# A change to a kernel

A Trainium2 kernel in raw Bass. Each change is traced through the code before it is run; then its result is given, and at the end why.

## The inputs

From the reference program:

~~~python
D_MODEL = 1024
BATCH = 1
SEQ = 256
DEPTH = 1
DEC_BATCH = 8
DEC_SEQ = 1
PAST_LEN = 1024
PAGE_SIZE = 128
CONV_WIDTH = D_MODEL // 4
CONV_K = 3
ATTN_HEAD_DIM = 64
ATTN_HEADS = (D_MODEL - CONV_WIDTH) // ATTN_HEAD_DIM
ATTN_WIDTH = ATTN_HEADS * ATTN_HEAD_DIM
D_MIX = CONV_WIDTH + ATTN_WIDTH
D_IN_PROJ = 3 * CONV_WIDTH + 3 * ATTN_WIDTH
DILATED_PATTERNS = ((128, 1), (512, 4), (2048, 16))
WINDOW_MAX = max(w for w, _ in DILATED_PATTERNS)
ATTN_SCALE = 1.0 / math.sqrt(ATTN_HEAD_DIM)
N_BUCKETS = 32
MAX_DISTANCE = WINDOW_MAX
MEM_TOKENS = 256
MEM_HEADS = 4
MEM_HEAD_DIM = D_MODEL // MEM_HEADS
MEM_WIDTH = MEM_HEADS * MEM_HEAD_DIM
MEM_SCALE = 1.0 / math.sqrt(MEM_HEAD_DIM)
N_EXPERTS = 32
TOP_K = 4
D_FF = D_MODEL
SWIGLU_LIMIT = 7.0
SWIGLU_ALPHA = 1.702
EXPERT_BLOCK = 128
LN_EPS = 1e-5
DEEPNORM_ALPHA = (2 * DEPTH) ** 0.25
DEEPNORM_BETA = (8 * DEPTH) ** -0.25
NEG_INF = -1e30
kernel_name = 'hymba_conv_dilated_attn_moe_decoder_step'
~~~

The reference program's inputs, by name, type and shape:

~~~text
x_prompt: float32 [1, 256, 1024]
x_sample: float32 [8, 1, 1024]
mem_prompt: float32 [1, 256, 1024]
cache_win_k: float32 [1, 8, 1024, 12, 64]
cache_win_v: float32 [1, 8, 1024, 12, 64]
state_conv: float32 [1, 8, 2, 256]
cache_mem_k: float32 [1, 8, 256, 4, 256]
cache_mem_v: float32 [1, 8, 256, 4, 256]
rel_bias_table: float32 [32, 12]
w_in: float32 [1, 1024, 3072]
w_conv: float32 [1, 3, 256]
w_out: float32 [1, 1024, 1024]
ln1_g: float32 [1, 1024]
ln1_b: float32 [1, 1024]
w_mem_q: float32 [1, 1024, 1024]
w_mem_k: float32 [1, 1024, 1024]
w_mem_v: float32 [1, 1024, 1024]
w_mem_o: float32 [1, 1024, 1024]
ln2_g: float32 [1, 1024]
ln2_b: float32 [1, 1024]
w_router: float32 [1, 1024, 32]
b_router: float32 [1, 32]
w_gate_up: float32 [1, 32, 1024, 2048]
b_gate_up: float32 [1, 32, 2048]
w_down: float32 [1, 32, 1024, 1024]
b_down: float32 [1, 32, 1024]
ln3_g: float32 [1, 1024]
ln3_b: float32 [1, 1024]
~~~

## The kernel

This version passes the check below. Parts that the changes do not touch are left out, as marked.

~~~python
import math
from contextlib import ExitStack
import numpy as np
import concourse.bass as bass
from concourse import mybir
F32 = mybir.dt.float32
BF16 = mybir.dt.bfloat16
F32R = mybir.dt.float32r
I32 = mybir.dt.int32
ALU = mybir.AluOpType
ACT = mybir.ActivationFunctionType
AX = mybir.AxisListType
P = 128
D = 1024
DC = D // P
NP_ = 256
NS = 8
T = NP_ + NS
TCH = [(0, P), (P, P), (2 * P, NS)]
CW = 256
H = 12
E = 64
AW = H * E
# ... lines 24 to 26 left out
MT = 256
NX = 32
# ... lines 29 to 35 left out
RING = 12
SHIFTS = 16
# ... lines 38 to 44 left out
GB0, GC0, HH0, Q0, K0, V0 = 0, 2, 4, 6, 12, 18
# ... lines 46 to 76 left out
        at[k] = (off, v.shape[1])
        off += v.shape[1]
    return np.concatenate(list(parts.values()), 1).astype(np.float32), at
# ... lines 80 to 86 stand in the diff
    s += [("wout", i) for i in range(4)] + [("wmq", i) for i in range(4)]
    for i in MEM_PAIRS:
        s += [("mqb", i), ("mk", 2 * i), ("mk", 2 * i + 1)]
    s += [("mv", b) for b in range(NS)] + [("wmo", i) for i in range(4)]
    return s
# ... lines 92 to 97 stand in the diff
ROUND = 4 * PER_EXPERT
def decoder_layer(nc, x_prompt, x_sample, mem_prompt, cache_win_k, cache_win_v, state_conv, cache_mem_k,
                  cache_mem_v, rel_bias_table, w_in, w_conv, w_out, ln1_g, ln1_b, w_mem_q, w_mem_k, w_mem_v,
                  w_mem_o, ln2_g, ln2_b, w_router, b_router, w_gate_up, b_gate_up, w_down, b_down, ln3_g,
                  ln3_b, const, y_prompt, y_sample, o_wk, o_wv, o_conv, o_mk, o_mv, o_sk, o_sv, o_sconv):
    ctx = ExitStack()
# ... lines 104 to 117 stand in the diff
        psf = ps[:, :, :].rearrange("p b n -> p (b n)")
        scratch_bias = nc.dram_tensor("scratch_bias", [H, SHIFTS, 384], F32, kind="Internal").ap()
        scratch_q = nc.dram_tensor("scratch_q", [NS, AW], F32, kind="Internal").ap()
        scratch_mq = nc.dram_tensor("scratch_mq", [NS, D], F32, kind="Internal").ap()
        scratch_self = nc.dram_tensor("scratch_self", [NS, H], F32, kind="Internal").ap()
        top = [0]
        def region(n):
            a = top[0]
            top[0] += n
            return a
        def view(a, *dims):
            n = int(np.prod(dims))
            v = arena[:, a:a + n] if a < ARENA else late[:, a - ARENA:a - ARENA + n]
            if len(dims) == 2:
                return v.rearrange("p (a b) -> p a b", a=dims[0])
            if len(dims) == 3:
                return v.rearrange("p (a b c) -> p a b c", a=dims[0], b=dims[1])
            return v
        a_const = region(NCONST)
        cst = view(a_const, NCONST)
        def con(name):
            a, n = CONST_AT[name]
            return cst[:, a:a + n]
        ident = con("ident")
# ... lines 142 to 150 left out
        xT = view(a_xT, DC, T)
        a_xh = region(3 * D)
        xh = view(a_xh, 3, D)
        a_bgu = region(2 * D)
        bgu3 = view(a_bgu, D).bitcast(BF16)
        xs3 = view(a_bgu + D, D // 2).bitcast(BF16)
        a_proj = region(24 * T)
        proj = view(a_proj, 24, T)
        mqT = view(a_proj + Q0 * T, DC, T)
        ks_nat = view(a_proj, AW)
        vs_nat = view(a_proj + AW, AW)
        knat = view(a_proj + V0 * T, 2, AW)
        a_mix = region(DC * T)
        mixT = view(a_mix, DC, T)
        a_memT = region(DC * MT)
        memT = view(a_memT, DC, MT)
        memkT = view(a_memT, DC, MT)
        memk_nat = view(a_xh, 2, D)
        qs_nat = view(a_xh + 2 * D, D)
        a_ss = region(200)
        ssc = view(a_ss, 200)
        assert top[0] <= ARENA, (top[0], ARENA)
# ... lines 173 to 195 stand in the diff
        par = tiny(6 + 4 * DC)
        wc = par[:, 0:6].rearrange("p (k c) -> p k c", k=3)
        gcol, bcol = ([par[:, 6 + DC * (2 * i + j):6 + DC * (2 * i + j) + DC] for i in range(2)] for j in range(2))
        par_rows = view(a_xh + D + 384, P)
# ... lines 200 to 204 left out
        tab = tiny(H)
        tab8 = tiny(NS * H)
# ... lines 207 to 211 left out
        dself = tiny(H)
# ... lines 213 to 237 left out
        lgt, gtm, eqm, cum, posm, gat, rex = (view(m2 + 96 * i, 3, NX) for i in (0, 1, 2, 3, 5, 6, 7))
        msk = view(m2 + 384, 48).bitcast(BF16).rearrange("p (t e) -> p t e", t=3)
        lgTs = view(m2 + 768, T)
        top8 = view(m2 + 768 + T, 3, 8)
# ... lines 242 to 249 stand in the diff
        s_ident = sem("s_ident")
        s_x0 = sem("s_x0")
        s_par = sem("s_par")
# ... lines 253 to 258 left out
        s_zero = sem("s_zero")
        s_xT = sem("s_xT")
        s_xT_out = sem("s_xT_out")
        s_mT = sem("s_mT")
        s_mT_out = sem("s_mT_out")
        s_xhi = sem("s_xhi")
        s_xlo = sem("s_xlo")
        s_whi = sem("s_whi")
        s_wlo = sem("s_wlo")
        s_wused = sem("s_wused")
        s_bgu = sem("s_bgu")
        s_bcut = sem("s_bcut")
        s_brest = sem("s_brest")
# ... lines 272 to 275 left out
        s_bt = sem("s_bt")
        s_bt_out = sem("s_bt_out")
        s_bscr = sem("s_bscr")
# ... lines 279 to 284 stand in the diff
        s_ka = sem("s_ka")
        s_mr = sem("s_mr")
        s_alpha = sem("s_alpha")
        s_first = sem("s_first")
        s_yz = sem("s_yz")
        s_spread = sem("s_spread")
        s_conv = sem("s_conv")
        s_sc = sem("s_sc")
        s_nm = sem("s_nm")
        s_ex = sem("s_ex")
        s_pn = sem("s_pn")
# ... lines 296 to 299 left out
        s_kq = sem("s_kq")
# ... lines 301 to 315 left out
        s_selfd = sem("s_selfd")
# ... lines 317 to 361 left out
        def loads(n):
            return {"wk": 3, "wv": 3, "qb": 0, "mqb": 0}.get(STREAM[n][0], 1)
        def landed_at(n):
            return 16 * sum(loads(m) for m in range(n % RING, n + 1, RING))
        LBASE = [16 * sum(loads(m) for m in range(s, NPRE, RING)) for s in range(RING)]
        def arrived(eng, key):
            n = AT[key]
            if key[0] in ("qb", "mqb"):
                if key[0] == "qb":
                    eng.wait_ge(s_spread, 16 * (key[1] + 1))
                else:
                    eng.wait_ge(s_mq[key[1]], 16)
                return
            eng.wait_ge(landed[n % RING], landed_at(n))
        def slot(key):
            return ring[:, AT[key] % RING, :]
        def quarters(key):
            return slot(key).rearrange("p (k n) -> p k n", k=4)
        def halves(key):
            return slot(key).rearrange("p (k n) -> p k n", k=2)
        DENSE = ["win"] * 6 + ["wmv"] * 2 + ["wmk"] * 2 + ["wout"] * 2 + ["wmq"] * 2 + ["wmo"] * 2
        GROUP0 = {w: DENSE.index(w) for w in ("win", "wmv", "wmk", "wout", "wmq", "wmo")}
        TILE0 = {"win": 0, "wmv": 24, "wmk": 28, "wout": 32, "wmq": 40, "wmo": 48}
        def reader_done(eng, n):
            what, i = STREAM[n]
            if what == "xp":
                eng.wait_ge(s_xT, DC)
# ... lines 389 to 395 stand in the diff
                else:
                    per = 2 if what in ("wmv", "wmk") else 4
                    eng.wait_ge(s_dn, TILE0[what] + per * (i // 2 + 1))
            elif what == "qb":
                eng.wait_ge(s_kq, 2 * i + 2)
            elif what == "wk":
                eng.wait_ge(s_kr, i + 1)
            elif what == "mqb":
                by_dve, by_pool = ([o.index(b) for b in (2 * i, 2 * i + 1) if b in o] for o in (BY_DVE, BY_POOL))
                if by_dve:
                    eng.wait_ge(s_kr2, max(by_dve) + 1)
                if by_pool:
                    eng.wait_ge(s_kq, NS + max(by_pool) + 1)
            elif what == "mk":
                if i in BY_ACT:
                    eng.wait_ge(s_ka, BY_ACT.index(i) + 1)
                else:
                    summed = BY_DVE + tuple(b for b in BY_POOL if b not in BY_ACT)
                    eng.wait_ge(s_kr2, summed.index(i) + 1)
            else:
                eng.wait_ge(s_sav, i // 4 + 1 + (2 if what == "mv" else 0))
        def expert_slot(m):
            m %= ESLOTS
            return extra[m] if m < 4 else ring[:, (NPRE + m - 4) % RING, :]
        def expert_landed(m):
            m %= ESLOTS
            return landed_extra[m] if m < 4 else landed[(NPRE + m - 4) % RING]
# ... lines 423 to 428 stand in the diff
            if p % 4 == 3:
                eng.wait_ge(s_dn, p + 1)
            else:
                eng.wait_ge(s_wused, 3 * (p // 4) + p % 4 + 1)
        WPIECES = 2 * 12
# ... lines 434 to 439 left out
        def _(sp):
            sp.dma_start(ident, const[:, 0:P]).then_inc(s_ident, 16)
            for j in range(2):
# ... lines 443 to 445 left out
                if j == 0:
                    sp.dma_start(xh[0:NS, 2, :], x_sample.rearrange("b s d -> (b s) d")).then_inc(s_ident, 16)
            sp.dma_start(cst[:, P:NCONST], const[:, P:NCONST]).then_inc(s_const, 16)
            sp.dma_start(tab[0:NX, :], rel_bias_table).then_inc(s_const, 16)
            sp.dma_start(xh[0:2 * NS, 0, 0:CW], state_conv[0].rearrange("b k c -> (b k) c")).then_inc(s_const, 16)
            for n, (what, i) in enumerate(STREAM):
# ... lines 452 to 465 left out
                elif what in ("wk", "wv"):
# ... lines 467 to 471 left out
                    sp.dma_start(two[:, 1, 0:AW], c[896:PAST]).then_inc(done, 16)
# ... lines 473 to 475 left out
            def item_load(e0, m):
                e, i = e0 + m // PER_EXPERT, m % PER_EXPERT
                dst, done = expert_slot(m), expert_landed(m)
                if i < 8:
                    src = gate_rows[bass.ds(e, 1), i * P:(i + 1) * P, :].rearrange("a p n -> (a p) n")
                    sp.dma_start(dst, src).then_inc(done, 16)
                else:
                    src = down_rows[bass.ds(e, 1), (i - 8) * 2 * P:(i - 7) * 2 * P, :].rearrange(
                        "a (k p) n -> p (a k) n", p=P)
                    sp.dma_start(dst.rearrange("p (k n) -> p k n", k=2), src).then_inc(done, 16)
# ... lines 486 to 524 left out
            for t in (LORDER[1], LORDER[0], LORDER[2]):
# ... lines 526 to 529 left out
                if t < 2:
                    sp.dma_start(yp[:, t, :], yo[:, t, :]).then_inc(s_yst, 16)
                else:
                    sp.dma_start(y_sample.rearrange("b s d -> (b s) d"), yo[0:NS, 2, :]).then_inc(s_yst, 16)
# ... lines 534 to 538 left out
        def _(pool):
            nc.gpsimd.memset(tab[NX:NX + 1, :], 1.0).then_inc(s_zero, 1)
            pool.wait_ge(s_zero, 1)
            nc.gpsimd.memset(xs3, 0.0).then_inc(s_xz, 1)
            pool.wait_ge(s_xz, 1)
            pool.wait_ge(s_const, 48)
            nc.gpsimd.tensor_copy(tab8[0:NX + 1, :].rearrange("p (b h) -> p b h", b=NS),
                                  tab[0:NX + 1, :].unsqueeze(1).broadcast_to((NX + 1, NS, H))).then_inc(s_zero, 1)
            pool.dma_start(par_rows[0:6, :], w_conv[0].rearrange("k (c p) -> (k c) p", p=P)).then_inc(s_par, 16)
            for i, v in enumerate((ln1_g, ln1_b, ln2_g, ln2_b)):
                pool.dma_start(par_rows[6 + DC * i:6 + DC * i + DC, :], v[0].rearrange("(c p) -> c p", p=P)).then_inc(
                    s_par, 16)
            with nc.allow_non_contiguous_dma(reason="one router bias per row"):
                pool.dma_start(brc[0:NX, :], b_router[0].rearrange("(e a) -> e a", a=1)).then_inc(s_par, 16)
            for i in range(3):
                pool.dma_start(bgu_f[NX * i:NX * i + NX, :], b_gate_up[0]).then_inc(s_bgu, 16)
            pool.dma_start(o_sconv[0, :, 0, :], state_conv[0, :, 1, :]).then_inc(s_stored, 16)
# ... lines 556 to 561 stand in the diff
                dst = ring[:, n % RING, 0:2 * width].rearrange("p (b n) -> p b n", b=2)
                pool.dma_start(dst, src[2 * i:2 * i + 2].unsqueeze(0).broadcast_to((P, 2, width))).then_inc(
                    done, 16)
            def products(kq, kk, width, b):
                arrived(pool, (kq, b // 2))
                arrived(pool, (kk, b))
                q = slot((kq, b // 2))[:, (b % 2) * width:(b % 2 + 1) * width]
                k = halves((kk, b))[:, :, 0:width]
                nc.gpsimd.tensor_tensor(k, k, q.unsqueeze(1).broadcast_to((P, 2, width)), ALU.mult).then_inc(
                    s_kq, 1)
# ... lines 572 to 582 stand in the diff
            pool.dma_start(rows(o_wk), knat).then_inc(s_kvst, 16)
            pool.dma_start(flat(o_sk), ks_nat[0:NS, :]).then_inc(s_kvst, 16)
            pool.dma_start(flat(o_sv), vs_nat[0:NS, :]).then_inc(s_kvst, 16)
# ... lines 586 to 591 left out
            pool.wait_ge(s_selfd, 1)
            pool.dma_start(scratch_self, dself[0:NS, :]).then_inc(s_selfw, 16)
# ... lines 594 to 596 left out
                    s_selfw, 16)
            mrows = lambda o: o[0, 0].rearrange("m h e -> m (h e)").rearrange("(k p) n -> p k n", p=P)
# ... lines 599 to 605 stand in the diff
                spread("mqb", scratch_mq, D, i, s_mq[i])
            for b in BY_POOL:
                products("mqb", "mk", D, b)
# ... lines 609 to 611 left out
            pool.dma_start(g3[:, 0, :], ln3_g.broadcast_to((P, D))).then_inc(s_g3, 16)
            pool.dma_start(g3[:, 1, :], ln3_b.broadcast_to((P, D))).then_inc(s_g3, 16)
            pool.wait_ge(s_yz, 1)
            pool.dma_start(yb[0:NX], b_down[0].rearrange("e (h n) -> e h n", h=2)).then_inc(s_first, 16)
            for t in range(2):
                pool.wait_ge(s_x2b, t + 1)
                nc.gpsimd.tensor_tensor(x3[:, t, 2, :], rest[:, t, :], x3[:, t, 1, :], ALU.subtract).then_inc(s_x3, 1)
# ... lines 619 to 621 left out
            nc.gpsimd.tensor_tensor(y1, y1, g3[:, 0, :], ALU.mult).then_inc(s_y1, 1)
            pool.wait_ge(s_y1, 1)
            nc.gpsimd.tensor_tensor(y1, y1, g3[:, 1, :], ALU.add).then_inc(s_y1, 1)
        @block.scalar
# ... lines 626 to 636 stand in the diff
            def high_part(p):
                if p >= WPIECES:
                    return
                if p % 2 == 0:
                    arrived(act, ("win", p // 2))
                if p >= 2:
                    piece_used(act, p - 2)
                nc.scalar.copy(w_hi[p % 2], win_piece(p)).then_inc(s_whi, 1)
            high_part(0)
            for g in range(6):
                for p in range(4 * g, 4 * g + 4):
                    high_part(p + 1)
# ... lines 649 to 664 stand in the diff
                parts = ((0, 256), (256, 512)) if wide_ else ((0, 128), (128, 384))
                for c, (a, z) in enumerate(parts):
                    src = ps[:, 4 + b, a:z] if wide_ else lg[:, b, a:z]
                    nc.scalar.activation(lg[:, b, a:z], src, ACT.Exp, bias=nm[:, b, c:c + 1],
                                         accum_out=sm[:, b, c:c + 1]).then_inc(s_ex, 1)
            def pt_out(h, n):
# ... lines 671 to 673 left out
                nc.scalar.copy(pt[:, h % 2, 0:n], ps[:, 6, 0:n]).then_inc(s_pt_out, 1)
            def av_out(h):
                act.wait_ge(s_av, h + 1)
                r = E * (h % 2)
                nc.scalar.copy(mixT[r:r + E, 2 + h // 2, 0:NP_], ps[r:r + E, 7, 0:NP_]).then_inc(s_av_out, 1)
            for step in range(H + 2):
# ... lines 680 to 686 left out
                if f is not None and f % 2 == 1:
                    g = f // 2
                    for m in range(2):
                        n = 24 + 2 * g + m
                        dst = (memv if g < 2 else memk_nat)[:, m, 512 * (g % 2):512 * (g % 2) + 512]
                        dense_out(n, dst, 512)
            def sample_exp(k, n, own_score):
# ... lines 694 to 696 left out
                if own_score:
                    nc.scalar.activation(es[0:n, 256:257], ssm[0:n, 0:1], ACT.Exp,
                                         bias=ssm[0:n, 2:3]).then_inc(s_sex, 1)
            def sample_av_out(k, width):
                for g in range(2):
                    act.wait_ge(s_sav, 2 * k + g + 1)
                    nc.scalar.copy(avs[:, g, 0:width], psf[:, 2048 + 1024 * g:2048 + 1024 * g + width]).then_inc(
                        s_sav_out, 1)
            def layer_norm(k):
                for t, (_, n) in enumerate(TCH):
# ... lines 707 to 709 left out
                    nc.scalar.activation(xh[0:n, t, :], psf[0:n, 512 * ROWB[t]:512 * ROWB[t] + D], ACT.Identity,
                                         bias=mv[0:n, t, 1:2], scale=rstd[0:n, t, 1:2]).then_inc(s_xh, 1)
# ... lines 712 to 757 left out
            for t, (_, n) in enumerate(TCH):
# ... lines 759 to 762 left out
                nc.scalar.copy(x3[:, t, 0, :] if t < 2 else xs3[0:n, :], psf[0:n, 512 * b:512 * b + D]).then_inc(
# ... lines 764 to 775 left out
            nc.scalar.copy(xTe, ps[:, 6:8, :].rearrange("p b (c n) -> p (b c) n", n=P)).then_inc(e_gx_out, 1)
            def pair(it, last=False):
                for a in range(2):
                    act.wait_ge(e_g2, 2 * it + (a + 1))
                    nc.scalar.activation(sg_, g2, ACT.Sigmoid, scale=1.702).then_inc(e_sig, 1)
                    if a == 1 and not last:
                        act.wait_ge(e_gx, it + 2)
                        nc.scalar.copy(xTe, ps[:, 6:8, :].rearrange("p b (c n) -> p (b c) n", n=P)).then_inc(
                            e_gx_out, 1)
                    act.wait_ge(e_at, 2 * it + (a + 2))
                    nc.scalar.copy(actT, ps[:, 2, :].rearrange("p (q n) -> p q n", q=4)).then_inc(e_at_out, 1)
                act.wait_ge(e_dn, 2 * it + 2)
                if last:
                    nc.scalar.copy(yb[:, 0, :], ps[:, 4, :]).then_inc(e_yb, 1)
                else:
                    nc.scalar.copy(yb, ps[:, 4:6, :]).then_inc(e_yb, 1)
# ... lines 792 to 796 left out
        def _(dve):
            own = [0]
            def link(ins):
                own[0] += 1
                ins.then_inc(dve_own, 1)
                dve.wait_ge(dve_own, own[0])
            dve.wait_ge(s_const, 48)
            def low_parts(p0, p1):
                for p in range(p0, p1):
# ... lines 806 to 825 stand in the diff
            nc.vector.tensor_copy(bself[0:NS * H, :], ps[0:NS * H, 5, 32:33]).then_inc(s_bt_out, 1)
# ... lines 827 to 856 stand in the diff
                    link(nc.vector.scalar_tensor_tensor(o, u[:, c, 0:NP_ - back], wc[:, tap, c:c + 1], o,
                                                        ALU.mult, ALU.add))
# ... lines 859 to 890 stand in the diff
                nc.vector.tensor_scalar(nm[:, b, :], mx[:, b, :], -1.0, None, ALU.mult).then_inc(s_nm, 1)
            def head_norm(h, parts):
                b = h % 2
                dve.wait_ge(s_ex, 2 * h + 2)
                link(nc.vector.reciprocal(rs[:, b, :], sm[:, b, :]))
                for c, (a, z) in enumerate(parts):
                    ins = nc.vector.tensor_scalar(lg[:, b, a:z], lg[:, b, a:z], rs[:, b, c:c + 1], None, ALU.mult)
                    ins.then_inc(s_pn, 1)
            def key_sums(kk, width, heads, b, n_products, done):
                dve.wait_ge(s_kq, n_products)
                n = width // heads
# ... lines 902 to 907 stand in the diff
                for c in range(2):
                    for h in range(MH):
                        k = halves(("mk", b))[:, c, MT * h:MT * h + MT]
                        q = slot(("mqb", b // 2))[:, (b % 2) * D + MT * h:(b % 2) * D + MT * h + MT]
                        to = (c * NS + b) * MH + h
                        ins = nc.vector.tensor_tensor_reduce(k, k, q, 1.0, 0.0, ALU.mult, ALU.add,
                                                             ssc[:, to:to + 1])
                ins.then_inc(s_kr2, 1)
# ... lines 916 to 922 stand in the diff
            for c in range(DC):
                dve.wait_ge(s_mkT, c + 1)
                nc.vector.tensor_copy(memkT[:, c, :], ps[:, 4 + c % 4, 0:MT]).then_inc(s_mkT_out, 1)
            def sample_softmax(k, heads):
# ... lines 927 to 935 left out
                nc.vector.tensor_scalar(ssm[0:n, 2:3], ssm[0:n, 1:2], -1.0, None, ALU.mult).then_inc(s_snm, 1)
# ... lines 937 to 941 left out
                nc.vector.tensor_scalar(es[0:n, 0:w], es[0:n, 0:w], ssm[0:n, 4:5], None, ALU.mult).then_inc(s_spn, 1)
# ... lines 943 to 946 left out
                if k == 0:
                    nc.vector.tensor_tensor(selfw[0:NS, 0:n], ps[0:NS, 6, 0:n], con("own")[0:NS, :],
                                            ALU.mult).then_inc(s_spT_out, 1)
                nc.vector.tensor_copy(pts[:, :, 0:n], ps[:, 5, 0:2 * n].rearrange("p (c n) -> p c n", c=2)).then_inc(
                    s_spT_out, 1)
            def sample_pick(k):
                for g in range(2):
# ... lines 954 to 956 left out
                    for c in range(HP if k == 0 else DC):
# ... lines 958 to 963 left out
                        else:
                            nc.vector.tensor_copy(mixT[:, c, c0:c0 + 4], lanes[:, c // 2, :]).then_inc(s_sat_out, 1)
            def residual(n0):
                for n in range(n0, n0 + DC):
                    dve.wait_ge(s_dn, n + 1)
                    x = xT[:, n - n0, :]
                    nc.vector.scalar_tensor_tensor(x, x, ALPHA, ps[:, n % 4, 0:T], ALU.mult, ALU.add).then_inc(
# ... lines 971 to 1132 left out
            nc.vector.tensor_tensor(gat, rex, wide(rsum.unsqueeze(2)), ALU.mult).then_inc(s_rt_out, 1)
# ... lines 1134 to 1136 left out
            nc.vector.tensor_scalar(xT, xT, ALPHA, None, ALU.mult).then_inc(s_alpha, 1)
            dve.wait_ge(s_rt, 4)
            for half in range(2):
                nc.vector.tensor_copy(SelT[0:NX, half, :], ps[0:NX, 3, 0:T]).then_inc(s_rt_out, 1)
# ... lines 1141 to 1145 left out
            def swiglu(k):
                dve.wait_ge(e_u2, k + 2)
                nc.vector.scalar_tensor_tensor(u2, u2, 1.0, g2, ALU.add, ALU.mult).then_inc(e_mul, 1)
# ... lines 1149 to 1151 left out
                nc.vector.tensor_tensor(act_, u2, sg_, ALU.mult).then_inc(e_act, 1)
            def add_scattered(n):
                dve.wait_ge(e_y_out, DC * n + 1)
                for c in range(DC):
                    dve.wait_ge(e_y, DC * n + (c + 1))
                    nc.vector.tensor_tensor(xT[:, c, :], xT[:, c, :], ps[:, 2 + c % 2, 0:T], ALU.add).then_inc(
# ... lines 1158 to 1162 left out
            with dve.Fori(0, pairs) as it:
# ... lines 1164 to 1167 left out
                nc.vector.tensor_copy(SelT[:, 0, :], ps[:, 3, 0:T]).then_inc(e_st_out, 1)
                nc.vector.tensor_copy(SelT[0:64, 1, :], ps[64:P, 3, 0:T]).then_inc(e_st_out, 1)
                nc.vector.tensor_copy(SelT[64:P, 1, :], ps[0:64, 3, 0:T]).then_inc(e_st_out, 1)
# ... lines 1171 to 1182 left out
        def _(pe):
            mm = nc.tensor.matmul
            tp = nc.tensor.transpose
            pe.wait_ge(s_ident, 32)
            x2 = halves(("xp", 0))
# ... lines 1188 to 1220 stand in the diff
            def dense_half(what, i, tiles):
                arrived(pe, (what, i))
# ... lines 1223 to 1225 left out
                for j in range(count):
# ... lines 1227 to 1230 left out
                    for k in range(4):
                        kk = 4 * (i % 2) + k
# ... lines 1233 to 1237 left out
            def columns(x):
                return [(lambda n: ps[:, n % 4, 0:T],
                         lambda w, k, kk, j=j: w[:, k, P * j:P * j + P],
                         lambda w, k, kk: x[:, kk, :]) for j in range(4)]
            def token_rows(x):
                return [(lambda n: ps[:, n % 4, :],
                         lambda w, k, kk, m=m: x[:, kk, P * m:P * m + P],
                         lambda w, k, kk: w[:, k, :]) for m in range(2)]
            def win_half(i):
                for p in (2 * i, 2 * i + 1):
                    pe.wait_ge(s_wlo, p + 1)
                    for j in range(4):
                        n = 4 * (i // 2) + j
                        if p % 4 == 0 and n >= 4:
                            pe.wait_ge(s_dn_out, n - 3)
# ... lines 1253 to 1261 stand in the diff
                    if p % 4 < 3:
                        ins.then_inc(s_wused, 1)
# ... lines 1264 to 1273 stand in the diff
            for i in range(6, 12):
# ... lines 1275 to 1281 stand in the diff
            for k, (src, t) in enumerate([(V0, 0), (V0, 1), (V0, 2), (K0, 0), (K0, 1), (K0, 2)]):
                turn(k + 1, proj[:, src:src + HP, :], TCH[t][0], TCH[t][1], HP)
            def scores(h):
# ... lines 1285 to 1290 left out
                mm(ps[:, b, P:3 * P], q[:, P:2 * P], k[:, 0:2 * P], start=True, stop=True).then_inc(s_sc, 1)
# ... lines 1292 to 1298 left out
            def values(h):
# ... lines 1300 to 1303 left out
                v = vnat[:, :, E * h:E * h + E]
                mm(ps[r:r + E, 7, 0:P], v[:, 0, :], pt[:, h % 2, 0:P], start=True, stop=True)
# ... lines 1306 to 1312 stand in the diff
                if 1 <= step <= H:
                    probs_turned(step - 1)
                if step >= 2:
                    values(step - 2)
                f = FILL.get(step)
# ... lines 1318 to 1328 left out
            def sample_attention(k, heads, vv, width):
# ... lines 1330 to 1350 left out
                for g in range(2):
                    terms = [0, 1, 2] if k == 0 else [0, 1]
# ... lines 1353 to 1404 left out
            turn(7, mqT, NP_, NS, DC)
            for h in range(H, H + MH + 2):
                j = h - H
                if j < MH:
# ... lines 1409 to 1415 stand in the diff
                                     memkT[:, 2 * j + ec, :], start=(ec == 0), stop=(ec == 1))
                    ins.then_inc(s_sc, 1)
# ... lines 1418 to 1616 left out
~~~

## The check

Each version is built for the chip and then run in the instruction-level simulator with its race detector on. The run must end, and the outputs must be finite and agree with the reference within bounds. A version can fail by a data race, a semaphore race, a deadlock, NaN or inf, wrong values, a read of memory that it has not written, or a refusal by the build. The simulator fills memory that was never written with NaN and refuses most reads of bytes that still belong to an earlier tile.

## Change 1, to the kernel above

~~~diff
--- before.py
+++ after.py
@@ -80,7 +80,7 @@
 CONST, CONST_AT = constants()
 NCONST = CONST.shape[1]
 def stream():
-    s = [("xp", 0), ("mp", 0)] + [("win", i) for i in range(12)]
+    s = [("xp", 0)] + [("win", i) for i in range(4)] + [("mp", 0)] + [("win", i) for i in range(4, 12)]
     for i in range(4):
         s += [("qb", i), ("wk", 2 * i), ("wk", 2 * i + 1), ("wmv", i)]
     s += [("wmk", i) for i in range(4)] + [("wv", b) for b in range(NS)]
@@ -92,6 +92,7 @@
 STREAM = stream()
 AT = {key: n for n, key in enumerate(STREAM)}
 NPRE = len(STREAM)
+NATB = (4, 4, 6, 0, 2, 4, 6, 4)
 FILL = {1: 0, 2: 1, 4: 2, 5: 3, 7: 4, 8: 5, 10: 6, 11: 7}
 PER_EXPERT = 12
 ESLOTS = 16
@@ -104,14 +105,17 @@
     with ctx:
         def sem(name):
             return ctx.enter_context(nc.semaphore(name))
+        with ExitStack() as split:
+            ring_split = split.enter_context(nc.sbuf_tensor("ring_split", [P, RING, 2048], F32R))
         ring = ctx.enter_context(nc.sbuf_tensor("ring", [P, RING, 2048], F32))
-        LATE = 2 * AW + H * 256 + 2 * D + 2 * 512 + 2 * 512
+        EARLY = 2 * DC * T + 2 * 1024
+        SPLIT_HEADS = 3
+        LATE = EARLY + (H - SPLIT_HEADS) * 256 + 128
         ARENA = 28590 - LATE
         arena = ctx.enter_context(nc.sbuf_tensor("arena", [P, ARENA], F32))
         with ExitStack() as early:
             x_split = early.enter_context(nc.sbuf_tensor("x_split", [P, 2, DC, T], F32R))
-            w_split = early.enter_context(nc.sbuf_tensor("w_split", [P, 2, 2, 1024], F32R))
-        assert 2 * DC * T + 4 * 1024 <= LATE
+            w_split = early.enter_context(nc.sbuf_tensor("w_split", [P, 2, 1024], F32R))
         late = ctx.enter_context(nc.sbuf_tensor("late", [P, LATE], F32))
         nswi = ctx.enter_context(nc.sbuf_tensor("nswi", [1, 4], I32))
         ps = ctx.enter_context(nc.psum_tensor("ps", [P, 8, 512], F32))
@@ -173,23 +177,25 @@
         top[0] = ARENA
         a_vnat = region(2 * AW)
         vnat = view(a_vnat, 2, AW)
-        a_bias = region(H * 256)
-        bias = view(a_bias, H, 256)
         a_memv = region(2 * D)
         memv = view(a_memv, 2, D)
         a_lg = region(2 * 512)
         lg = view(a_lg, 2, 512)
         a_pt = region(2 * 512)
         pt = view(a_pt, 2, 512)
-        assert top[0] == ARENA + LATE
+        a_tail = region(3 * D)
+        assert top[0] == ARENA + LATE and a_tail <= ARENA + EARLY
+        bias_parts = (view(a_mix + 4 * T, SPLIT_HEADS, 256), view(ARENA + EARLY, H - SPLIT_HEADS, 256))
+        def bias_of(h):
+            return bias_parts[0][:, h, :] if h < SPLIT_HEADS else bias_parts[1][:, h - SPLIT_HEADS, :]
         x_hi, x_lo = ([x_split[:, i, c, :] for c in range(DC)] for i in range(2))
-        w_hi, w_lo = ([w_split[:, b, i, :] for b in range(2)] for i in range(2))
-        bgu_f = view(a_mix, 2 * D)
+        w_hi = [w_split[:, b, :] for b in range(2)]
+        bgu_f = view(a_proj + K0 * T, 2 * D)
         b_row = view(a_xh + D, 384)
-        es = view(a_bias, 264)
-        pts = view(a_bias + 264, 2, 128)
-        selfw = view(a_bias + 264 + 256, 128)
-        avs = view(a_bias + 264 + 384, 2, D)
+        es = view(a_tail, 264)
+        pts = view(a_tail + 264, 2, 128)
+        selfw = view(a_tail + 264 + 256, 128)
+        avs = view(a_tail + 264 + 384, 2, D)
         stT = tiny(2 * 16).rearrange("p (c n) -> p c n", c=2)
         us = tiny(2 * NS).rearrange("p (c b) -> p c b", c=2)
         ul = tiny(2 * 2).rearrange("p (c k) -> p c k", c=2)
@@ -242,8 +248,8 @@
         left, rsum = (view(m2 + 792 + T + 3 * i, 3) for i in range(2))
         cmax, over, lim4 = view(m2 + 798 + T, 1), view(m2 + 799 + T, 1), view(m2 + 800 + T, 4)
         assert 804 + T <= 2 * AW
-        extra = [view(a, 2048) for a in (a_memT, a_memv, a_lg, a_bias + D)]
-        yo = view(a_bias, 3, D)
+        extra = [view(a, 2048) for a in (a_memT, a_memv, a_lg, a_tail + D)]
+        yo = view(a_tail, 3, D)
         landed = [sem(f"landed{s}") for s in range(RING)]
         landed_extra = [sem(f"landed_extra{i}") for i in range(4)]
         s_const = sem("s_const")
@@ -279,6 +285,7 @@
         s_bias = sem("s_bias")
         s_nat = sem("s_nat")
         s_nat_out = sem("s_nat_out")
+        s_nat_act = sem("s_nat_act")
         s_qscr = sem("s_qscr")
         s_mq = [sem(f"s_mq{i}") for i in range(4)]
         s_kr2 = sem("s_kr2")
@@ -389,7 +396,7 @@
             elif what == "mp":
                 eng.wait_ge(s_mT, DC)
             elif what == "win":
-                eng.wait_ge(s_wlo, 2 * i + 2)
+                piece_used(eng, 2 * i + 1)
             elif what in GROUP0:
                 if i % 2 == 0:
                     eng.wait_ge(s_half, GROUP0[what] + i // 2 + 1 - GROUP0["wmv"])
@@ -423,6 +430,8 @@
         def item_arrived(eng, r, m):
             base = 0 if m % ESLOTS < 4 else LBASE[(NPRE + m % ESLOTS - 4) % RING]
             eng.wait_ge(expert_landed(m), 48 * r + (16 * (m // ESLOTS) + 16 + base))
+        def w_lo(p):
+            return ring_split[:, AT[("win", p // 2)] % RING, 1024 * (p % 2):1024 * (p % 2) + 1024]
         def win_piece(p):
             return slot(("win", p // 2))[:, 1024 * (p % 2):1024 * (p % 2) + 1024]
         def piece_used(eng, p):
@@ -556,6 +565,12 @@
             pool.wait_ge(s_bt_out, 1)
             pool.dma_start(scratch_bias, b_row[0:H, :].unsqueeze(1).broadcast_to((H, SHIFTS, 384))).then_inc(
                 s_bscr, 16)
+            pool.wait_ge(s_bscr, 16)
+            for j in range(P // SHIFTS):
+                for i, (h0, h1) in enumerate(((0, SPLIT_HEADS), (SPLIT_HEADS, H))):
+                    diagonals = bass.AP(scratch_bias.tensor, P - 1 - SHIFTS * j + SHIFTS * 384 * h0,
+                                        [[383, SHIFTS], [SHIFTS * 384, h1 - h0], [1, 256]])
+                    pool.dma_start(bias_parts[i][SHIFTS * j:SHIFTS * j + SHIFTS], diagonals).then_inc(s_bias, 16)
             def spread(kind, src, width, i, done):
                 n = AT[(kind, i)]
                 reader_done(pool, n - RING)
@@ -572,11 +587,10 @@
             pool.wait_ge(s_nat_out, 1)
             pool.dma_start(scratch_q, qs_nat[0:NS, 0:AW]).then_inc(s_qscr, 16)
             pool.wait_ge(s_qscr, 16)
-            for b in range(NS):
-                if b % 2 == 0:
-                    spread("qb", scratch_q, AW, b // 2, s_spread)
-                products("qb", "wk", AW, b)
-            pool.wait_ge(s_nat_out, 7)
+            for i in range(NS // 2):
+                spread("qb", scratch_q, AW, i, s_spread)
+            pool.wait_ge(s_nat_out, 4)
+            pool.wait_ge(s_nat_act, 3)
             rows = lambda o: o[0, 0].rearrange("s h e -> s (h e)").rearrange("(k p) n -> p k n", p=P)
             flat = lambda o: o[0, :, 0].rearrange("b h e -> b (h e)")
             pool.dma_start(rows(o_wv), vnat).then_inc(s_kvst, 16)
@@ -599,7 +613,7 @@
             pool.wait_ge(s_dn_out, 32)
             pool.dma_start(mrows(o_mv), memv).then_inc(s_mst, 16)
             pool.dma_start(mrows(o_mk), memk_nat).then_inc(s_mst, 16)
-            pool.wait_ge(s_nat_out, 8)
+            pool.wait_ge(s_nat_out, 5)
             pool.dma_start(scratch_mq, qs_nat[0:NS, :]).then_inc(s_qscr, 16)
             pool.wait_ge(s_qscr, 32)
             for i in MEM_PAIRS:
@@ -626,11 +640,7 @@
         def _(act):
             for c in range(DC):
                 act.wait_ge(s_xT, c + 1)
-                nc.scalar.copy(xT[:, c, :], ps[:, c % 4, 0:T]).then_inc(s_xT_out, 1)
-                act.wait_ge(s_xT_out, c + 1)
-                nc.scalar.copy(x_hi[c], xT[:, c, :]).then_inc(s_xhi, 1)
-            act.wait_ge(s_bgu, 48)
-            nc.scalar.copy(bgu3[0:2 * NX, :], bgu_f[0:2 * NX, :]).then_inc(s_bcut, 1)
+                nc.scalar.copy(x_hi[c], ps[:, c, 0:T]).then_inc(s_xhi, 1)
             def dense_out(n, dst, width, scale=1.0):
                 act.wait_ge(s_dn, n + 1)
                 nc.scalar.activation(dst, ps[:, n % 4, 0:width], ACT.Copy, scale=scale).then_inc(s_dn_out, 1)
@@ -649,16 +659,17 @@
                 for n in range(4 * g, 4 * g + 4):
                     dense_out(n, proj[:, n, :], T, 0.125 if Q0 <= n < K0 else 1.0)
                 if g == 0:
+                    act.wait_ge(s_bgu, 48)
+                    nc.scalar.copy(bgu3[0:2 * NX, :], bgu_f[0:2 * NX, :]).then_inc(s_bcut, 1)
+                if g == 1:
                     act.wait_ge(s_brest, 1)
                     nc.scalar.copy(bgu3[0:NX, :], bgu_f[0:NX, :]).then_inc(s_bcut, 1)
-                if g == 1:
+                if g == 2:
                     act.wait_ge(s_brest, 2)
                     nc.scalar.copy(bgu3[0:3 * NX, :], bgu_f[0:3 * NX, :]).then_inc(s_bgu3, 1)
-            act.wait_ge(s_bscr, 16)
-            for j in range(P // SHIFTS):
-                diagonals = bass.AP(scratch_bias.tensor, P - 1 - SHIFTS * j,
-                                    [[383, SHIFTS], [SHIFTS * 384, H], [1, 256]])
-                act.dma_start(bias[SHIFTS * j:SHIFTS * j + SHIFTS], diagonals).then_inc(s_bias, 16)
+            for k, dst, n in ((2, vnat[:, 1, :], P), (4, knat[:, 0, :], P), (6, ks_nat[0:NS, :], NS)):
+                act.wait_ge(s_nat, k + 1)
+                nc.scalar.copy(dst, psf[0:n, 512 * NATB[k]:512 * NATB[k] + AW]).then_inc(s_nat_act, 1)
             def expo(h, wide_):
                 act.wait_ge(s_nm, h + 1)
                 b = h % 2
@@ -806,20 +817,14 @@
                     if p % 2 == 0:
                         arrived(dve, ("win", p // 2))
                     dve.wait_ge(s_whi, p + 1)
-                    if p >= 2:
-                        piece_used(dve, p - 2)
-                    nc.vector.tensor_tensor(w_lo[p % 2], win_piece(p), w_hi[p % 2].bitcast(F32),
+                    nc.vector.tensor_tensor(w_lo(p), win_piece(p), w_hi[p % 2].bitcast(F32),
                                             ALU.subtract).then_inc(s_wlo, 1)
             for c in range(DC):
+                dve.wait_ge(s_xT, c + 1)
+                nc.vector.tensor_copy(xT[:, c, :], ps[:, c, 0:T]).then_inc(s_xT_out, 1)
                 dve.wait_ge(s_xhi, c + 1)
-                nc.vector.tensor_tensor(x_lo[c], xT[:, c, :], x_hi[c].bitcast(F32), ALU.subtract).then_inc(s_xlo, 1)
-            for c in range(DC):
-                dve.wait_ge(s_mT, c + 1)
-                nc.vector.tensor_copy(memT[:, c, :], ps[:, 4 + c % 4, 0:MT]).then_inc(s_mT_out, 1)
-            dve.wait_ge(s_bcut, 1)
-            nc.vector.tensor_tensor(bgu_f[0:2 * NX, :], bgu_f[0:2 * NX, :], bgu3[0:2 * NX, :],
-                                    ALU.subtract).then_inc(s_brest, 1)
-            low_parts(0, 2)
+                nc.vector.tensor_tensor(x_lo[c], ps[:, c, 0:T], x_hi[c].bitcast(F32), ALU.subtract).then_inc(s_xlo, 1)
+            low_parts(0, 4)
             dve.wait_ge(s_bt, 1)
             nc.vector.tensor_copy(b_row[0:H, :], ps[0:H, 4, 0:384]).then_inc(s_bt_out, 1)
             nc.vector.tensor_copy(bsm, ps[:, 5, 0:2 * H].rearrange("p (c h) -> p c h", c=2)).then_inc(s_bt_out, 1)
@@ -827,30 +832,38 @@
             nc.vector.tensor_copy(stT, ps[:, 6, 0:32].rearrange("p (c n) -> p c n", c=2)).then_inc(s_bt_out, 1)
             nc.vector.tensor_copy(par, ps[:, 6, 32:32 + 6 + 4 * DC]).then_inc(s_bt_out, 1)
             def rows_out(k, dst, n, width):
-                b = (4, 4, 6, 4, 6, 4, 6)[k] if k < 7 else 4
+                b = NATB[k]
                 dve.wait_ge(s_nat, k + 1)
                 nc.vector.tensor_copy(dst, psf[0:n, 512 * b:512 * b + width]).then_inc(s_nat_out, 1)
-            low_parts(2, 6)
+            low_parts(4, 6)
+            dve.wait_ge(s_bcut, 1)
+            nc.vector.tensor_tensor(bgu_f[0:2 * NX, :], bgu_f[0:2 * NX, :], bgu3[0:2 * NX, :],
+                                    ALU.subtract).then_inc(s_brest, 1)
+            low_parts(6, 9)
+            for c in range(DC):
+                dve.wait_ge(s_mT, c + 1)
+                nc.vector.tensor_copy(memT[:, c, :], ps[:, 4 + c % 4, 0:MT]).then_inc(s_mT_out, 1)
+                if c == 3:
+                    low_parts(9, 10)
+            low_parts(10, 11)
             dve.wait_ge(s_bcut, 2)
-            nc.vector.tensor_tensor(bgu_f[0:NX, :], bgu_f[0:NX, :], bgu3[0:NX, :],
-                                    ALU.subtract).then_inc(s_brest, 1)
+            nc.vector.tensor_tensor(bgu_f[0:NX, :], bgu_f[0:NX, :], bgu3[0:NX, :], ALU.subtract).then_inc(s_brest, 1)
+            low_parts(11, 12)
             link(nc.vector.tensor_tensor(one3[0:3 * NX, :], ident[0:3 * NX, 0:NX], ident[0:3 * NX, NX:2 * NX],
                                          ALU.add))
             link(nc.vector.tensor_tensor(one3[0:3 * NX, :], one3[0:3 * NX, :], ident[0:3 * NX, 2 * NX:3 * NX],
                                          ALU.add))
-            low_parts(6, 16)
-            rows_out(0, qs_nat[0:NS, 0:AW], NS, AW)
-            low_parts(16, 18)
             dve.wait_ge(s_dn_out, 6)
             dve.wait_ge(s_par, 16 * 6)
             dve.wait_ge(s_bt_out, 5)
             u = proj[:, GC0:GC0 + 2, :]
             link(nc.vector.tensor_tensor(u, u, proj[:, HH0:HH0 + 2, :], ALU.mult))
+            low_parts(12, 13)
             nc.vector.tensor_copy(us, u[:, :, NP_:T]).then_inc(s_conv, 1)
             nc.vector.tensor_copy(ul, u[:, :, NP_ - 2:NP_]).then_inc(s_conv, 1)
-            link(nc.vector.tensor_scalar(mixT[:, 0, :], u[:, 0, :], wc[:, 2, 0:1], None, ALU.mult))
-            low_parts(18, 19)
-            link(nc.vector.tensor_scalar(mixT[:, 1, :], u[:, 1, :], wc[:, 2, 1:2], None, ALU.mult))
+            for c in range(2):
+                link(nc.vector.tensor_scalar(mixT[:, c, :], u[:, c, :], wc[:, 2, c:c + 1], None, ALU.mult))
+                low_parts(13 + c, 14 + c)
             for tap, back in ((1, 1), (0, 2)):
                 for c in range(2):
                     o = mixT[:, c, back:NP_]
@@ -859,32 +872,33 @@
                     o = mixT[:, c, NP_:T]
                     st = stT[:, c, :].rearrange("p (b k) -> p k b", k=2)[:, tap, :]
                     link(nc.vector.scalar_tensor_tensor(o, st, wc[:, tap, c:c + 1], o, ALU.mult, ALU.add))
-                low_parts(20 - tap, 21 - tap)
+                    p = 15 + 2 * (1 - tap) + c
+                    low_parts(p, p + 1)
+            rows_out(0, qs_nat[0:NS, 0:AW], NS, AW)
+            low_parts(19, 20)
             link(nc.vector.tensor_tensor(mixT[:, 0:2, :], mixT[:, 0:2, :], proj[:, GB0:GB0 + 2, :], ALU.mult))
-            low_parts(21, WPIECES)
+            low_parts(20, WPIECES)
+            rows_out(1, vnat[:, 0, :], P, AW)
+            rows_out(3, vs_nat[0:NS, :], NS, AW)
+            rows_out(5, knat[:, 1, :], P, AW)
             nc.vector.tensor_copy(beforeb, con("before")).then_inc(s_low, 1)
             nc.vector.tensor_copy(onesb, con("ones")).then_inc(s_low, 1)
-            rows_out(1, vnat[:, 0, :], P, AW)
-            rows_out(2, vnat[:, 1, :], P, AW)
-            rows_out(3, vs_nat[0:NS, :], NS, AW)
-            rows_out(4, knat[:, 0, :], P, AW)
-            rows_out(5, knat[:, 1, :], P, AW)
-            rows_out(6, ks_nat[0:NS, :], NS, AW)
-            dve.wait_ge(s_nat_out, 7)
-            dve.wait_ge(s_qscr, 16)
-            q_s = qs_nat[0:NS, 0:AW]
-            link(nc.vector.tensor_tensor(q_s, q_s, ks_nat[0:NS, :], ALU.mult))
-            nc.vector.tensor_reduce(dself[0:NS, :], q_s.rearrange("p (h e) -> p h e", h=H), AX.X, ALU.add).then_inc(
-                s_selfd, 1)
+            def own_scores():
+                dve.wait_ge(s_nat_act, 3)
+                dve.wait_ge(s_qscr, 16)
+                q_s = qs_nat[0:NS, 0:AW]
+                link(nc.vector.tensor_tensor(q_s, q_s, ks_nat[0:NS, :], ALU.mult))
+                nc.vector.tensor_reduce(dself[0:NS, :], q_s.rearrange("p (h e) -> p h e", h=H), AX.X,
+                                        ALU.add).then_inc(s_selfd, 1)
             def head_max(h):
                 b = h % 2
                 dve.wait_ge(s_sc, h + 1)
                 if h == 0:
-                    dve.wait_ge(s_bias, 16 * (P // SHIFTS))
+                    dve.wait_ge(s_bias, 32 * (P // SHIFTS))
                 if h >= 2:
                     dve.wait_ge(s_pt, h - 1)
                 for c, (a, z, w) in enumerate(((0, 128, 128), (128, 384, 0))):
-                    nc.vector.tensor_tensor_reduce(lg[:, b, a:z], ps[:, 4 + b, a:z], bias[:, h, w:256], 1.0, -3e38,
+                    nc.vector.tensor_tensor_reduce(lg[:, b, a:z], ps[:, 4 + b, a:z], bias_of(h)[:, w:256], 1.0, -3e38,
                                                    ALU.add, ALU.max, mx[:, b, c:c + 1]).then_inc(dve_own, 1)
                     own[0] += 1
                 dve.wait_ge(dve_own, own[0])
@@ -902,6 +916,12 @@
                 src = halves((kk, b))[:, :, 0:width].rearrange("p c (h e) -> p c h e", e=n)
                 dst = ssc[:, 0:2 * NS * heads].rearrange("p (c b h) -> p c b h", c=2, b=NS)[:, :, b, :]
                 nc.vector.tensor_reduce(dst, src, AX.X, ALU.add).then_inc(done, 1)
+            def key_products(b):
+                arrived(dve, ("qb", b // 2))
+                arrived(dve, ("wk", b))
+                q = slot(("qb", b // 2))[:, (b % 2) * AW:(b % 2 + 1) * AW]
+                k = halves(("wk", b))[:, :, 0:AW]
+                nc.vector.tensor_tensor(k, k, q.unsqueeze(1).broadcast_to((P, 2, AW)), ALU.mult).then_inc(s_kq, 1)
             def key_scores(b):
                 arrived(dve, ("mqb", b // 2))
                 arrived(dve, ("mk", b))
@@ -916,7 +936,10 @@
             for step in range(H + 1):
                 if step < H:
                     head_max(step)
+                if step == 1:
+                    own_scores()
                 if 2 <= step < 2 + NS:
+                    key_products(step - 2)
                     key_sums("wk", AW, H, step - 2, step - 1, s_kr)
                 if step < H:
                     head_norm(step, ((0, 128), (128, 384)))
@@ -1188,33 +1211,33 @@
             for c in range(DC):
                 if c % 4 == 0:
                     pe.wait_ge(landed[0] if c else s_x0, 16)
-                if c >= 4:
-                    pe.wait_ge(s_xT_out, c - 3)
                 cols = slice(P * c, P * c + P)
-                tp(ps[:, c % 4, 0:P], x2[:, 0, cols], ident)
-                tp(ps[:, c % 4, P:2 * P], x2[:, 1, cols], ident)
-                tp(ps[:, c % 4, NP_:T], xh[0:NS, 2, cols], ident[0:NS, 0:NS]).then_inc(s_xT, 1)
-            arrived(pe, ("mp", 0))
-            m2_ = halves(("mp", 0))
-            for c in range(DC):
-                if c >= 4:
-                    pe.wait_ge(s_mT_out, c - 3)
-                tp(ps[:, 4 + c % 4, 0:P], m2_[:, 0, P * c:P * c + P], ident)
-                tp(ps[:, 4 + c % 4, P:2 * P], m2_[:, 1, P * c:P * c + P], ident).then_inc(s_mT, 1)
-            pe.wait_ge(s_mT_out, DC)
-            pe.wait_ge(s_const, 48)
-            pe.wait_ge(s_zero, 2)
-            oh = con("oh")[0:NX + 1, :]
-            tb = tab[0:NX + 1, :]
-            mm(ps[0:H, 4, 0:384], tb, oh[:, 0:384], start=True, stop=True)
-            for c in range(2):
-                mm(ps[:, 5, c * H:(c + 1) * H], oh[:, 384 + c * P:384 + (c + 1) * P], tb, start=True, stop=True)
-            mm(ps[0:NS * H, 5, 32:33], tab8[0:NX + 1, :], oh[:, 640:641], start=True, stop=True)
-            for c in range(2):
-                tp(ps[:, 6, 16 * c:16 * c + 16], xh[0:2 * NS, 0, P * c:P * c + P], ident[0:2 * NS, 0:2 * NS])
-            pe.wait_ge(s_par, 16 * 6)
-            n_par = 6 + 4 * DC
-            tp(ps[:, 6, 32:32 + n_par], par_rows[0:n_par, :], ident[0:n_par, 0:n_par]).then_inc(s_bt, 1)
+                tp(ps[:, c, 0:P], x2[:, 0, cols], ident)
+                tp(ps[:, c, P:2 * P], x2[:, 1, cols], ident)
+                tp(ps[:, c, NP_:T], xh[0:NS, 2, cols], ident[0:NS, 0:NS]).then_inc(s_xT, 1)
+            def turn_memory():
+                arrived(pe, ("mp", 0))
+                pe.wait_ge(s_bt_out, 5)
+                m2_ = halves(("mp", 0))
+                for c in range(DC):
+                    if c >= 4:
+                        pe.wait_ge(s_mT_out, c - 3)
+                    tp(ps[:, 4 + c % 4, 0:P], m2_[:, 0, P * c:P * c + P], ident)
+                    tp(ps[:, 4 + c % 4, P:2 * P], m2_[:, 1, P * c:P * c + P], ident).then_inc(s_mT, 1)
+            def small_turns():
+                pe.wait_ge(s_const, 48)
+                pe.wait_ge(s_zero, 2)
+                oh = con("oh")[0:NX + 1, :]
+                tb = tab[0:NX + 1, :]
+                mm(ps[0:H, 4, 0:384], tb, oh[:, 0:384], start=True, stop=True)
+                for c in range(2):
+                    mm(ps[:, 5, c * H:(c + 1) * H], oh[:, 384 + c * P:384 + (c + 1) * P], tb, start=True, stop=True)
+                mm(ps[0:NS * H, 5, 32:33], tab8[0:NX + 1, :], oh[:, 640:641], start=True, stop=True)
+                for c in range(2):
+                    tp(ps[:, 6, 16 * c:16 * c + 16], xh[0:2 * NS, 0, P * c:P * c + P], ident[0:2 * NS, 0:2 * NS])
+                pe.wait_ge(s_par, 16 * 6)
+                n_par = 6 + 4 * DC
+                tp(ps[:, 6, 32:32 + n_par], par_rows[0:n_par, :], ident[0:n_par, 0:n_par]).then_inc(s_bt, 1)
             def stay_awake(n, out):
                 for _ in range(n):
                     mm(out, ident, ident, start=True, stop=True)
@@ -1253,9 +1276,9 @@
                         for k in range(2):
                             kk = 2 * (p % 4) + k
                             cols = slice(512 * k + P * j, 512 * k + P * j + P)
-                            terms = ((w_hi, x_hi), (w_hi, x_lo), (w_lo, x_hi))
+                            terms = ((w_hi[p % 2], x_hi), (w_hi[p % 2], x_lo), (w_lo(p), x_hi))
                             for m, (w, x) in enumerate(terms):
-                                ins = mm(ps[:, n % 4, 0:T], w[p % 2][:, cols], x[kk],
+                                ins = mm(ps[:, n % 4, 0:T], w[:, cols], x[kk],
                                          start=(kk == 0 and m == 0), stop=(kk == 7 and m == 2))
                         if p % 4 == 3:
                             ins.then_inc(s_dn, 1)
@@ -1264,10 +1287,16 @@
             pe.wait_ge(s_xlo, DC)
             for i in range(6):
                 win_half(i)
+                if i == 1:
+                    small_turns()
+                if i == 3:
+                    turn_memory()
             def turn(k, src, col, n, chunks):
-                b = (4, 4, 6, 4, 6, 4, 6)[k] if k < 7 else 4
-                if k in (3, 4, 5, 6):
-                    pe.wait_ge(s_nat_out, k - 1)
+                b = NATB[k]
+                if k == 5:
+                    pe.wait_ge(s_nat_out, 2)
+                if k == 6:
+                    pe.wait_ge(s_nat_act, 1)
                 for c in range(chunks):
                     ins = tp(psf[0:n, 512 * b + P * c:512 * b + P * c + P], src[:, c, col:col + n], ident)
                 ins.then_inc(s_nat, 1)
@@ -1275,7 +1304,7 @@
                 win_half(i)
                 if i == 6:
                     pe.wait_ge(s_dn_out, 12)
-                    pe.wait_ge(s_bt_out, 5)
+                    pe.wait_ge(s_mT_out, DC)
                     turn(0, proj[:, Q0:K0, :], NP_, NS, HP)
             pe.wait_ge(s_dn_out, 24)
             pe.wait_ge(s_nat_out, 1)
@@ -1306,7 +1335,8 @@
                 mm(ps[r:r + E, 7, P:NP_], v[:, 0, :], pt[:, h % 2, P:NP_], start=True, stop=False)
                 mm(ps[r:r + E, 7, P:NP_], v[:, 1, :], pt[:, h % 2, NP_:NP_ + P], start=False,
                    stop=True).then_inc(s_av, 1)
-            pe.wait_ge(s_nat_out, 7)
+            pe.wait_ge(s_nat_out, 4)
+            pe.wait_ge(s_nat_act, 3)
             for step in range(H + 2):
                 if step < H:
                     scores(step)
@@ -1409,7 +1439,7 @@
                     if j >= 2:
                         pe.wait_ge(s_ex, 2 * h - 2)
                     if j == 0:
-                        pe.wait_ge(s_nat_out, 8)
+                        pe.wait_ge(s_nat_out, 5)
                     for qc in range(2):
                         for ec in range(2):
                             ins = mm(ps[:, 4 + h % 2, MT * qc:MT * qc + MT], mqT[:, 2 * j + ec, P * qc:P * qc + P],
~~~

### Trace

1. The hunks in order.
 - Stream: `("mp",0)` moves behind win 3. So xp=0, win0..3=1..4, mp=5, win4..11=6..13, the rest unchanged from 14.
 - `NATB` gives PSUM banks for the turns.
 - `ring_split` (F32R) aliases `ring`; `w_split` halves; the expression for LATE changes; the bias is split between `a_mix+4T` and `ARENA+EARLY`.
 - `bgu_f` moves to `a_proj+K0*T`; es, pts, selfw, avs, extra[3] and yo move to `a_tail`.
 - `s_nat_act` is new; the win reader wait becomes `piece_used(2i+1)`; `w_lo(p)` writes in place in the ring.
 - Pool: bias diagonals are issued here, q spreads lose the products, waits are renumbered.
 - ACT: x_hi straight from PSUM, bgu3 later, three turn copies. DVE: reordered, with `key_products`.
 - PE: 8 banks for xT, `small_turns`, `turn_memory`, new turn waits.

2. Space. T=264. EARLY = 2*8*264+2048 = 6272. LATE = 6272+9*256+128 = 8704 words; ARENA = 19886. Late regions: 1536 vnat + 2048 memv + 1024 lg + 1024 pt = 5632, then tail 3072, which is 8704. The assert `top[0] == ARENA + LATE` holds, and a_tail offset 5632 <= 6272 holds. Arena plus late stays 28590 words. Old LATE was 1536+3072+2048+1024+1024 = 8704, the same, so the arena assert is unchanged. The split tensors (4224+2048 = 6272 words) fit under late. The bias tail, 6272..8576, lies past x_split and w_split, so it is free while the split is live. The tail uses es..avs = 264+384+2048 = 2696 <= 3072, and extra[3] at a_tail+1024 takes 2048, ending at 3072. These close.

3. Bias overlap with vnat, memv, lg, pt: vnat 0..1536, memv to 3584, lg to 4608, pt to 5632, all below 6272. Do vnat and memv overlay x_split (0..4224)? Yes, as before. vnat writes wait on `s_nat` k+1, and turns 1.. come after win_half(11) on PE, after which x_split is dead. PE completes in order by the Trainium skill's tensor engine page. The lg writes cover 3584..4608, across x_lo and w_hi (4224..6272), and follow the scores, which are later on PE. Closed.

4. Bias part 0 at a_mix+4T, 3*256 = 768 words: mixT chunks 4..6 (1056..1824). Who writes mixT chunks 4..7 while heads 0..2 need the bias? `av_out(h)` writes `mixT[.., 2+h//2]`: chunk 4 at h=4. Bias heads 0..2 are read by head_max(0..2). av of head 4 is after head 4's softmax, which follows head_max(2) on DVE. Conv writes chunks 0 and 1. Sample attention writes come later. Closed. Is a_mix free earlier? bgu_f used to sit there and has moved. Nothing printed uses mixT chunks 4..6 in between.

5. bgu_f at a_proj+18*T, 2048 words: V0=18 is K0=12 plus 6, so K0*T=3168..5216, which is proj chunks 12..19.75. proj chunks 12.. are written by dense_out for g=3 (n=12..15). Last bgu_f read: ACT at g==2, `s_bgu3` copy, before g=3 on ACT. That copy waits `s_brest` 2, from DVE. ACT queue is FIFO, but is completion ordered? The bgu_f read by the third copy on ACT against the later ACT write `proj[:,12]` is a same-engine write after read in a strict FIFO, with a wait on s_dn between. The old version had similar same-engine orders. DVE's reads and writes of bgu_f precede s_brest. Pool DMA writes bgu_f at the start: does anything use the area then? No. xs3 memset is at a_bgu. Does bgu_f reach knat at a_proj+V0*T=4752? knat is written after the turns. Closed.

6. Does the in-place bgu sequence agree? ACT: after g=0 copy 64 rows (bcut 1); DVE subtracts 64 rows (brest 1); ACT after g=1 copies 32 rows (bcut 2); DVE subtracts (brest 2); ACT after g=2 copies 96 rows. Same scheme. Hazard: the ACT copy of g=0 waits s_bgu 48, already issued at the start by Pool before its other waits. It closes.

7. DVE/ACT/PE deadlock walk. ACT: x_hi c waits s_xT c+1. DVE copies xT from the same bank c after s_xT c+1, while ACT reads bank c at the same time. Both engines read PSUM bank c, quadrants all, with nothing ordering them: ACT `nc.scalar.copy(x_hi[c], ps[:, c, 0:T])` waits only `s_xT` c+1, and DVE `nc.vector.tensor_copy(xT[:, c, :], ps[:, c, 0:T])` waits only `s_xT` c+1. The Trainium skill's PSUM page says a ScalarE read with a VectorE read on one bank × quadrant raises a collision on 20 of 20 executes. Question: does the check's race detector count read against read? The stated categories include "a PSUM bank conflict among them".

8. Is there any ordering that hides it? For c=0, PE's third transpose into bank 0 increments s_xT to 1. ACT has no prior instruction; DVE waited `s_const` 48 first, and `low_parts` is only defined there. s_const needs the three further loads, so DVE may start later than ACT for c=0, but no semaphore says that ACT's copy has finished. DVE waits s_xhi only after its own copy. For c=1..7 ACT runs ahead of DVE in practice, since banks are all separate and PE does not wait for either engine. In the second half, after landed[0], PE emits c=4..7 and ACT copies c=4 as DVE does. Nothing orders the pair. In the passing kernel ACT alone read bank c, with DVE reading from SBUF.

9. Before judging, the other places. w_lo in ring: `tensor_tensor(w_lo(p), win_piece(p), w_hi...)` in place, F32R output over the same bytes. ACT reads win_piece(p) and raises s_whi p+1, which DVE waits on. The DMA reuse of the slot waits `piece_used(2i+1)`: p%4=1 gives s_wused 3*(p//4)+2, and p%4=3 gives s_dn p+1. PE finishes a piece before that count. win_half waits s_wlo p+1, and the last s_dn of piece 4g+3 is 4g+4 = p+1. Closed. w_hi[p%2] overwritten by ACT waits piece_used(p-2), but DVE also reads w_hi[p-2]; PE's use of piece p-2 waited s_wlo p-1, so closed.

10. Banks. x turns use 0..7, and win group 0 writes bank n%4, n=0..3, after `s_xlo` DC: all reads done, ACT's too through s_xhi. small_turns after win_half(1) uses 4..6. DVE's low_parts(0,4) then bt waits: PE needs s_wlo 4 for win_half(1), given. win_half(2),(3) need s_wlo 8; DVE does s_bt copies, low 4..6, bcut 1 (ACT g=0 done, from s_dn 4), low 6..9. ACT high_part(7) follows. turn_memory after win_half(3): DVE then copies memT c=0..3, low 9, c=4..7. Piece 9 needs s_whi 10, which needs piece_used(7), done before. The remaining bt_out 5 wait is met. low 10 needs ACT high(10): piece_used(8), where PE must leave turn_memory; PE needs s_mT_out 4 only from DVE, and proceeds. bcut 2 comes after g=1, fine. low 11 follows. The dn_out 6 wait: ACT dense_out n up to 7 was before bcut 2. s_brest 2 is issued before ACT g==2 needs it. u needs proj 2..5. No cycle.

11. Turns. Bank 4 for k=0,1,5,7; 6 for k=2,6; 0 for 3; 2 for 4. AW=768 words spans banks b and b+1. k=1 waits nat_out 1, k=5 waits nat_out 2 (k=1), k=6 waits nat_act 1 (k=2). Banks 0..3 follow s_dn_out 24. DVE order 0,1,3,5 gives counts 1..4; k=7 gives 5. DVE waits `s_nat` 4 and 6, ACT 3, 5, 7. Closed. small key: qb spreads without interleaved products rely on reader_done of n-12; qb i=3 at AT 26 overwrites slot of n=14 (qb0), whose reader is `s_kq` 2: key_products now run in DVE steps 2 and 3, needing bias waits 32*8 = 256, which Pool issued before. Pool's spread 3 waits on DVE step 3; DVE step 1 own_scores waits nat_act 3 and s_qscr 16, before spreads. head_max(2) needs scores on PE, after nat_out 4. No cycle shows; s_kq totals remain 8 from DVE, then Pool's NS+.

12. Weighing. The pipeline, space, aliasing and counts close on the printed lines. The one place left open is step 7's read-read pair on each of the eight xT banks, which nothing orders. The simulator's treatment of two reads is not stated, although the skill describes it as an error on the chip. The softmax code in the passing kernel hands banks over through semaphores, and every printed PSUM reader there is a single engine at a time. The forecast is a bank conflict between ACT's x_hi copy and DVE's xT copy, met at the start of the run.

Verdict before the run: it fails with a data race (chance of passing: 36 in 100).

### Result

The version failed with a data race.

~~~text
PsumBankConflict: PSUM bank conflict (core 0): DVE READ(ps) and the earlier Activation READ(ps) both use PSUM bank 0, partitions 0-31, and nothing orders them: the earlier instruction is Activation instruction #1 and engine DVE is only synchronized with Activation instructions through #0.
Prior Instruction I-1267 : ACT TensorCopy wait:S[s_xT]>=1 out=[dt.float32r@x_split_set:[[4224, 128], [1, 264]]] in=[dt.float32@ps_set:[[4096, 128], [1, 264]]]  update:S[s_xhi]++1
Current Instruction I-1721 : DVE TensorCopy wait:S[s_xT]>=1 out=[dt.float32@arena_set+1953:[[19886, 128], [1, 264]]] in=[dt.float32@ps_set:[[4096, 128], [1, 264]]]  update:S[s_xT_out]++1
~~~

## Trying a fix

Step 7 of the trace found this fault: I-1267 is ACT's copy into `x_hi[0]`, I-1721 is DVE's copy into `xT[:, 0, :]`, both on PSUM bank 0 and both waiting only `s_xT` >= 1. DVE must wait `s_xhi` first. Separately, the `s_spread` increments of successive q spreads need ordering.

~~~diff
--- before.py
+++ after.py
@@ -590,4 +590,5 @@
             for i in range(NS // 2):
                 spread("qb", scratch_q, AW, i, s_spread)
+                pool.wait_ge(s_spread, 16 * (i + 1))
             pool.wait_ge(s_nat_out, 4)
             pool.wait_ge(s_nat_act, 3)
@@ -822,6 +823,6 @@
             for c in range(DC):
                 dve.wait_ge(s_xT, c + 1)
+                dve.wait_ge(s_xhi, c + 1)
                 nc.vector.tensor_copy(xT[:, c, :], ps[:, c, 0:T]).then_inc(s_xT_out, 1)
-                dve.wait_ge(s_xhi, c + 1)
                 nc.vector.tensor_tensor(x_lo[c], ps[:, c, 0:T], x_hi[c].bitcast(F32), ALU.subtract).then_inc(s_xlo, 1)
             low_parts(0, 4)
~~~

ACT's read of each bank now ends before DVE reads it, and `s_xlo` still releases the banks to PE. ACT needs nothing from DVE in that loop, so no cycle arises. The removed `products` calls also held successive spreads apart on `s_spread`; the Pool wait restores that, so a DVE wait for 16 cannot count a later spread. The new wait needs only its own DMA. Left-out lines with old counts or bank uses are the main remaining risk. Chance of passing: 72 in 100.

The patched version passed the check.

The run confirms the pair of waits on the xT banks and shows no further fault; the patched version was not run on a chip. The patch cures the fault and keeps the change. It gives up the simultaneous reads of one bank and the overlap of q spreads. A semaphore for each spread, as `s_mq` has, would keep that overlap. No run tested the `s_spread` hunk alone, so no run shows its need; it rests on the reading of the code given below.

## Why change 1 failed

The deciding rule, given by the message and by the Trainium skill's PSUM page, is that two engines may not use one bank and quadrant unordered, reads included. That page measured errors and wrong data for ScalarE-read with VectorE-read.

Before the change ACT alone read the x transposes, from banks 0 to 3, and DVE formed x_lo from `xT[:, c, :]` in SBUF.

The trace in hindsight. The forecast was right, and step 7 decided it. Its quoted phrase "a PSUM bank conflict among them" does not stand in the check's text, which names data races and the other listed faults.

Step 3 is false in "Yes, as before" for memv. The old layout put memv at 4608 of the late region, behind the bias and past x_split's end at 4224, so of the two only vnat overlaid x_split before. The ordering that step 3 gives still covers the new overlap.

Step 5 is false in "bgu_f at a_proj+18*T": the line is `bgu_f = view(a_proj + K0 * T, 2 * D)` with K0 = 12. The range 3168..5216 that the step then uses is right.

Step 6 is false in "already issued at the start by Pool before its other waits": the s_bgu loads follow Pool's waits on `s_zero`, `s_xz` and `s_const` 48. This is harmless here.

Step 12 is false in "The one place left open". Step 11 passed over the shared `s_spread`. With the interleaved products gone, spreads 0 and 1 need, once `scratch_q` is written, only win1 and win4 finished, so both can be in flight and `16 * (key[1] + 1)` can be met by mixed increments. For these DMA increments, one that a wait did not count is safe only when ordered after the wait or after the increments counted; spread 1's were ordered after neither. The patched version orders them by a Pool wait after each spread. No run shown reports this fault.

Step 8's "ACT runs ahead of DVE in practice" is a guess. The result settles step 12's doubt about read against read.

To carry over. When a change makes a second engine read or write a PSUM bank in a quadrant that another engine uses, check that the two accesses are ordered by the completion of one of them; a wait of both on the same producer does not order them. When a compute step between DMAs is removed, check whether DMAs sharing one semaphore can now be in flight together.
